# A change to a kernel

A Trainium2 kernel in raw Bass. Each change is traced through the code before it is run; then its result is given, and at the end why.

## The inputs

From the reference program:

~~~python
D_MODEL = 1024
BATCH = 1
SEQ = 256
DEPTH = 1
CTX_LEN = 256
GRID_W = 64
D_RNN = 1024
RNN_HEADS = 4
RNN_HEAD_DIM = D_RNN // RNN_HEADS
CONV_W = 4
LRU_C = 8.0
D_POOL = 1024
POOL_WINDOWS = (2, 4, 8, 16)
POOL_GROUP = D_POOL // len(POOL_WINDOWS)
IN_COLS = 2 * D_RNN + D_POOL + 2 * D_MODEL
N_EXPERTS = 32
TOP_K = 4
D_FF = 1024
SWIGLU_LIMIT = 7.0
SWIGLU_ALPHA = 1.702
EPS = 1e-6
kernel_name = 'hybrid_rglru_pool_moe_block'
_drawn_inputs = setup_inputs
def setup_inputs(seed: int = 0) -> dict:
    key = jax.random.key(seed)
    ks = iter(jax.random.split(key, 40))
    f32 = jnp.float32
    L = DEPTH
    def nrm(shape, scale):
        return jax.random.normal(next(ks), shape, f32) * scale
    def gain(shape):
        return 1.0 + 0.05 * jax.random.normal(next(ks), shape, f32)
    u = jax.random.uniform(next(ks), (L, 2, D_RNN), f32, minval=0.9, maxval=0.999)
    a0 = u ** (1.0 / LRU_C)
    lam = jnp.log(a0) - jnp.log1p(-a0)
    return {
        'x': nrm((BATCH, SEQ, D_MODEL), 1.0),
        'c': nrm((BATCH, D_MODEL), 1.0),
        'ctx': nrm((BATCH, CTX_LEN, D_MODEL), 1.0),
        'c_ctx': nrm((D_MODEL,), 1.0),
        'w_mod': nrm((L, D_MODEL, 6 * D_MODEL), 0.5 * D_MODEL ** -0.5),
        'b_mod': nrm((L, 6 * D_MODEL), 0.02),
        'norm_pre_mix': gain((L, D_MODEL)),
        'norm_post_mix': gain((L, D_MODEL)),
        'norm_pre_ffn': gain((L, D_MODEL)),
        'norm_post_ffn': gain((L, D_MODEL)),
        'w_in': nrm((L, D_MODEL, IN_COLS), D_MODEL ** -0.5),
        'conv_w': nrm((L, CONV_W, D_RNN), CONV_W ** -0.5),
        'conv_b': nrm((L, D_RNN), 0.02),
        'lru_wa': nrm((L, 2, RNN_HEADS, RNN_HEAD_DIM, RNN_HEAD_DIM), RNN_HEAD_DIM ** -0.5),
        'lru_ba': nrm((L, 2, D_RNN), 0.02),
        'lru_wx': nrm((L, 2, RNN_HEADS, RNN_HEAD_DIM, RNN_HEAD_DIM), RNN_HEAD_DIM ** -0.5),
        'lru_bx': nrm((L, 2, D_RNN), 0.02),
        'lru_lambda': lam,
        'pool_w': nrm((L, len(POOL_WINDOWS), POOL_GROUP, POOL_GROUP), POOL_GROUP ** -0.5),
        'pool_scale': 1.0 + 0.1 * jax.random.normal(next(ks), (L, D_POOL), f32),
        'w_rnn_proj': nrm((L, D_RNN, D_MODEL), D_RNN ** -0.5),
        'w_pool_proj': nrm((L, D_POOL, D_MODEL), D_POOL ** -0.5),
        'w_out': nrm((L, D_MODEL, D_MODEL), D_MODEL ** -0.5),
        'router_w': nrm((L, D_MODEL, N_EXPERTS), D_MODEL ** -0.5),
        'router_b': nrm((L, N_EXPERTS), 0.01),
        'exp_w1': nrm((L, N_EXPERTS, D_MODEL, 2 * D_FF), D_MODEL ** -0.5),
        'exp_b1': nrm((L, N_EXPERTS, 2 * D_FF), 0.02),
        'exp_w2': nrm((L, N_EXPERTS, D_FF, D_MODEL), D_FF ** -0.5),
        'exp_b2': nrm((L, N_EXPERTS, D_MODEL), 0.02),
    }
def setup_inputs(seed=0):
    import zlib
    import numpy as np
    out = dict(_drawn_inputs(seed))
    spreads = {}
    factors = {'norm_post_ffn': 4.13, 'lru_ba': 8.0, 'lru_bx': 8.0, 'exp_b1': 8.0, 'exp_b2': 8.0}
    for name, (base, spread) in spreads.items():
        noise = np.random.default_rng([zlib.crc32(name.encode()), seed]).standard_normal(out[name].shape)
        drawn = base * np.exp(spread * noise) if base else spread * noise
        out[name] = __import__('jax').numpy.asarray(drawn.astype(out[name].dtype))
    for name, factor in factors.items():
        out[name] = (out[name] * factor).astype(out[name].dtype)
    return out
~~~

## The kernel

This version passes the check below. Parts that the changes do not touch are left out, as marked.

~~~python
from contextlib import ExitStack
import numpy as np
import concourse.bass as bass
from concourse import mybir
F32 = mybir.dt.float32
I32 = mybir.dt.int32
U32 = mybir.dt.uint32
ALU = mybir.AluOpType
ACT = mybir.ActivationFunctionType
AX = mybir.AxisListType
ds = bass.ds
P = 128
D = 1024
KT = D // P
SEQ = 256
CTX = 256
TOK = CTX + SEQ
# ... lines 18 to 36 left out
EPS = 1e-6
LIMIT = 7.0
ALPHA = 1.702
CHUNK = 256
CW = KT * CHUNK
BANK = 512
HALF = 512
NSLOT = 18
# ... lines 45 to 51 stand in the diff
RING_CHUNKS = 4 + 2 * HEADS + 4 + 12 + 1 + 8
GM_SLOTS = [ROWS_AT, M2, XC, XC + 1]
GM_AT = [0, 1, 0, 1, 0, 1, 0, 2, 3, 0, 2, 3, 0, 2, 3, 0]
GM_EARLY = 7
ROWS1 = [("c", 8), ("c_ctx", 8), ("norm_pre_mix", 8), ("norm_post_mix", 8), ("norm_pre_ffn", 8),
         ("norm_post_ffn", 8), ("b_mod", 48), ("conv_w", 32)]
ROWS2 = [("conv_b", 8), ("lru_ba", 16), ("lru_bx", 16), ("lru_lambda", 16), ("pool_scale", 8)]
COL = {}
for _rows, _base in ((ROWS1, 0), (ROWS2, P)):
    _at = _base
    for _name, _n in _rows:
        COL[_name] = _at
        _at += _n
# ... lines 65 to 71 stand in the diff
    for kind in ("gg", "mr", "mp"):
        plan += [(kind, c, "A") for c in range(4)]
    plan += [("pw", g, "A") for g in range(4)]
    plan += [("rs", n, "A") for n in range(8)]
    plan += [("pp", c, "V") for c in range(4)]
    plan += [("rp", c, "V") for c in range(4)]
    for t in range(TT):
        plan += [("vt", 2 * t, "A"), ("vt", 2 * t + 1, "V"), ("lg", t, "V"), ("rk", t, "V")]
    return plan
def build(nc, I, out):
    ctx = ExitStack()
    with ctx:
        def sb(name, shape, dt=F32):
            return ctx.enter_context(nc.sbuf_tensor(name, shape, dt))
        def sem(name):
            return ctx.enter_context(nc.semaphore(name))
        arena = sb("arena", [P, NSLOT * CW])
        def slot(n, w=CW):
            return arena[:, n * CW:n * CW + w]
        vtokb = sb("vtokb", [P, 2048])
        x1b = sb("x1b", [P, 2048])
        temps = sb("temps", [P, 4096])
# ... lines 94 to 98 left out
        psum = [ctx.enter_context(nc.psum_tensor(f"bank{b}", [P, BANK], F32)) for b in range(8)]
        ident = sb("ident", [P, P])
        ones = sb("ones", [P, P])
# ... lines 102 to 108 left out
        vecT = sb("vecT", [P, NVEC])
        modT = sb("modT", [P, 32])
        sT = sb("sT", [P, 32 * KT])
        small = sb("small", [P, 160])
        lamw = sb("lamw", [P, 8 * 16])
        amod = sb("amod", [P, 2 * KT])
        stat = sb("stat", [P, 32])
# ... lines 116 to 124 left out
        xin = arena[:, XC * CW:(XC + 2) * CW].rearrange("p (t d) -> p t d", t=4)
        xc = arena[:, XC * CW:(XC + 2) * CW].rearrange("p (j t) -> p j t", j=KT)
        uT = arena[:, UT * CW:(UT + 2) * CW].rearrange("p (j t) -> p j t", j=KT)
        m1 = temps[:, 0:2048]
        m2 = slot(M2)
        ypT = temps[:, 2048:4096].rearrange("p (j t) -> p j t", j=KT)
        mgT = m1.rearrange("p (j t) -> p j t", j=KT)
        hT = vtokb[:, :].rearrange("p (j t) -> p j t", j=KT)
        gT = x1b[:, :].rearrange("p (j t) -> p j t", j=KT)
        x1 = x1b[:, :].rearrange("p (t d) -> p t d", t=TT)
        vtok = vtokb[:, :].rearrange("p (t d) -> p t d", t=TT)
# ... lines 136 to 142 stand in the diff
        ACC_ROWS = [("g1", "sh2"), ("sc2", "g2")]
        o = WIN * CW
        GP = 2 * ROWS * PROW
        xpp = arena[:, o:o + 4 * GP].rearrange("p (g r q) -> p g r q", g=4, q=PROW)
        winA = arena[:, o + 4 * GP:o + 5 * GP].rearrange("p (r q) -> p r q", q=PROW)
        winB = arena[:, o + 5 * GP:o + 6 * GP].rearrange("p (r q) -> p r q", q=PROW)
        CP = CTX + CONV - 1
        xrp = RB[:, 0:4 * CP].rearrange("p (b s t) -> p b s t", b=2, s=2)
        def tmp(n):
            a = TMP * CW + n * 1024
            return arena[:, a:a + 1024].rearrange("p (j t) -> p j t", j=2)
# ... lines 154 to 187 left out
        xg = temps[:, 0:512].rearrange("p (h j c) -> p h j c", h=2, j=4)
        xgt = temps[:, 512:1024]
        actT = temps[:, 1024:1536].rearrange("p (h j c) -> p h j c", h=2, j=4)
        yS = temps[:, 1536:2048]
        glu, sg, lin, actf = (temps[:, 2048 + q * HALF:2560 + q * HALF] for q in range(4))
        mout = temps[:, 0:2048].rearrange("p (t d) -> p t d", t=TT)
        wo_w = [slot(n).rearrange("p (k n) -> p k n", k=2) for n in OUT_SLOTS]
# ... lines 195 to 204 stand in the diff
        modrow_ready, coef_read, wo_landed, wo_done = (
            sem(n) for n in ("modrow_ready", "coef_read", "wo_landed", "wo_done"))
        mout_ready = sem("mout_ready")
        cnt_done, cnt_read = sem("cnt_done"), sem("cnt_read")
        ct_done, ct_read = sem("ct_done"), sem("ct_read")
        brow_landed, rows_ready = sem("brow_landed"), sem("rows_ready")
        bsel_ready, xgt_ready, xT_done, xg_ready = sem("bsel_ready"), sem("xgt_ready"), sem("xT_done"), sem("xg_ready")
        actT_done, actT_ready = sem("actT_done"), sem("actT_ready")
        out_written = sem("out_written")
        consts_ready, pads_ready = sem("consts_ready"), sem("pads_ready")
        job_done = sem("job_done")
        read_act, read_dve = sem("read_act"), sem("read_dve")
# ... lines 217 to 223 stand in the diff
        merged_ready = sem("merged_ready")
        ssq2_ready, var2, root2, x1_ready, v_ready, ssq3_ready, var3, root3 = (
            sem(n) for n in ("ssq2_ready", "var2", "root2", "x1_ready", "v_ready", "ssq3_ready", "var3", "root3"))
        neg_max, exps_ready, mask_ready, comb_ready = (
            sem(n) for n in ("neg_max", "exps_ready", "mask_ready", "comb_ready"))
        table_ready, table_done, items_ready = sem("table_ready"), sem("table_done"), sem("items_ready")
        sel_ready, selw_ready, gather_done = sem("sel_ready"), sem("selw_ready"), sem("gather_done")
        glu_ready, sig_ready, act_ready = sem("glu_ready"), sem("sig_ready"), sem("act_ready")
        spread_done, gt_ready, y_ready, scatter_done = (
            sem(n) for n in ("spread_done", "gt_ready", "y_ready", "scatter_done"))
        ssq4_ready, var4, root4, out_ready = sem("ssq4_ready"), sem("var4"), sem("root4"), sem("out_ready")
        act_warm = sem("act_warm")
        act_chain, dve_chain, pool_chain, tail_chain = sem("act_chain"), sem("dve_chain"), sem("pool_chain"), sem("tail_chain")
        plan = front_plan()
        number, reads = {}, {"A": 0, "V": 0}
        read_at = []
        for kind, n, reader in plan:
# ... lines 241 to 248 left out
        def bank_of(kind, n):
            return psum[TAIL_BANK.get((kind, n), 4 + number[kind, n] % 4)]
        def read_of(kind, n):
            reader, count = read_at[number[kind, n]]
            return (read_act if reader == "A" else read_dve), count
        def cols(w, c):
            return w[:, c * CHUNK:(c + 1) * CHUNK].rearrange("(k p) n -> p k n", p=P)
        w_in, w_mod = I["w_in"][0], I["w_mod"][0]
# ... lines 257 to 263 stand in the diff
                c = [(I[w][0, d, h].rearrange("(k p) n -> p k n", p=P), q * 512)
                     for q, w in enumerate(("lru_wa", "lru_wx"))]
            elif kind in ("gg", "xp", "mr", "mp"):
                c = [(cols(w_in, {"gg": 4, "xp": 8, "mr": 12, "mp": 16}[kind] + n), 0)]
            elif kind == "pw" and n == 0:
                c = [(I["pool_w"][0].rearrange("g (k p) n -> p g k n", p=P), 0)]
            elif kind in ("rp", "pp"):
                c = [(cols(I[{"rp": "w_rnn_proj", "pp": "w_pool_proj"}[kind]][0], n), 0)]
# ... lines 272 to 278 left out
        def chunk_of(kind, n):
            return slot(RING_SLOTS[chunk_no[kind, n] % RING])
        def chunk_used(n):
# ... lines 282 to 287 stand in the diff
        NF = len(chunks)
        assert NF == RING_CHUNKS
        assert [chunk_no["rp", c] % RING for c in range(4)] == [1, 2, 3, 0]
# ... lines 291 to 306 left out
        def load_vectors(eng, names):
            for name, n in names:
                src = I[name]
                while len(src.shape) > 1:
                    src = src.rearrange({2: "a b -> (a b)", 3: "a b c -> (a b c)"}[len(src.shape)])
                src = src.rearrange("(r q) -> r q", q=P)
                c = COL[name]
                o = c // P * P
                eng.dma_start(vstage[c - o:c - o + n, o:o + P], src).then_inc(vecs_landed, 16)
        def xrows(src):
            return src.broadcast_to([P, src.shape[-1]])
        block = ctx.enter_context(nc.Block())
        @block.sync
        def _(sp):
# ... lines 321 to 334 stand in the diff
                    dst = arena[:, at + o:at + o + w]
                    if len(src.shape) == 4:
                        dst = dst.rearrange("p (g k n) -> p g k n", g=src.shape[1], k=src.shape[2])
                    else:
                        dst = dst.rearrange("p (k n) -> p k n", k=src.shape[1])
                    sp.dma_start(dst, src).then_inc(ring_landed[n % RING], 16)
                if n == chunk_no["mr", 3]:
                    sp.wait_ge(lru_done, 2 * HEADS)
                    for g, c in (("g1", 2), ("sh2", 3), ("sc2", 4), ("g2", 5)):
                        sp.dma_start(brow[g], xrows(I["b_mod"][0:1, c * D:(c + 1) * D])).then_inc(brow_landed, 16)
                    for g, name in (("g1", "norm_post_mix"), ("sc2", "norm_pre_ffn"), ("g2", "norm_post_ffn")):
                        sp.dma_start(nrow[g], xrows(I[name])).then_inc(brow_landed, 16)
                if n == chunk_no["pp", 2]:
                    sp.wait_ge(job_done, number["mp", 3] + 1)
                    load_expert(0, 0, 0)
                if n == chunk_no["pp", 3]:
                    sp.wait_ge(job_done, number["pw", 3] + 1)
                    load_expert(0, 0, 1)
                if n == chunk_no["rp", 0]:
                    sp.wait_ge(job_done, number["rs", 7] + 1)
# ... lines 355 to 357 left out
            sp.wait_ge(rows_ready, 1)
            load_expert(0, 0, 2)
            load_expert(0, 0, 3)
            sp.wait_ge(*chunk_used(chunk_no["rp", 1]))
            sp.wait_ge(*chunk_used(chunk_no["rp", 2]))
            load_expert(0, 0, 4)
            sp.wait_ge(*chunk_used(chunk_no["rp", 3]))
            load_expert(0, 0, 5)
            sp.dma_start(x1, I["x"][0].rearrange("(t p) d -> p t d", p=P)).then_inc(xres_landed, 16)
            sp.wait_ge(wo_done, 2 * TT)
            load_expert(1, 1, 0)
            load_expert(1, 1, 1)
            sp.wait_ge(ssq3_ready, TT)
            sp.wait_ge(v_ready, TT)
            load_expert(1, 1, 2)
            sp.dma_start(b2s, I["exp_b2"][0]).then_inc(b2_landed, 16)
            for q in range(1, E - 1):
                if q == FETCHED:
                    sp.wait_ge(items_ready, 1)
                e = q if q < FETCHED else sp.value_load(tabE[0:1, q + (q > TWICE):q + (q > TWICE) + 1], min_val=0, max_val=E - 1)
                for c in range(CPI):
                    n = q * CPI + c - WSLOTS
                    if n >= 0:
                        sp.wait_ge(w_used, place_done(n // CPI) * CPI + n % CPI + 1)
                        load_expert(q, e, c)
            last_item = sp.value_load(more[0:1, 0:1], min_val=0, max_val=MORE - 1) + (NP - 1)
            with sp.Fori(NP - 1, last_item + 1) as i:
                e = sp.value_load(tabE[0:1, ds(i, 1)], min_val=0, max_val=E - 1)
                for c in range(CPI):
                    sp.wait_ge(w_used, (i - 1) * CPI + (c + 1))
                    load_expert(E - 2, e, c)
            for t in range(TT):
                for half in range(2):
                    r = slice(half * HALF, (half + 1) * HALF)
                    sp.wait_ge(out_ready, 2 * t + half + 1)
                    sp.dma_start(out[0, t * P:(t + 1) * P, r], x1[:, t, r]).then_inc(out_written, 16)
            sp.wait_ge(out_written, 16 * 2 * TT)
        @block.gpsimd
        def _(pool):
            g = nc.gpsimd
            chain = [0]
            def link(ins):
# ... lines 400 to 407 stand in the diff
            link(g.memset(ones[:, :], 1.0))
            g.affine_select(out=ident[:, :], in_=ident[:, :], compare_op=ALU.not_equal, fill=1.0, base=0,
                            pattern=[[-1, P]], channel_multiplier=1)
            g.affine_select(out=upper[:, :], in_=upper[:, :], compare_op=ALU.is_gt, fill=0.0, base=0,
                            pattern=[[1, P]], channel_multiplier=-1).then_inc(consts_ready, 1)
# ... lines 413 to 419 left out
            link(g.tensor_copy(jcol[:, :], iotaI[:, 0:1]))
            g.memset(xrp[:, :, :, 0:2], 0.0)
            g.memset(xrp[:, :, :, CP - 1:CP], 0.0).then_inc(consts_ready, 1)
# ... lines 423 to 429 stand in the diff
                    pool.wait_ge(lru_done, 2 * HEADS)
                if q in GM_AT[:n]:
                    pool.wait_ge(gm_done, max(m for m in range(n) if GM_AT[m] == q) + 1)
                pool.dma_start(slot(GM_SLOTS[q]), w_mod[k * P:(k + 1) * P, (h + 1) * CW:(h + 2) * CW]).then_inc(gm_landed[q], 16)
            unit = ident[:, :].rearrange("p (q e) -> p e q", q=4)
            def bias_rows_of(e):
                one = unit[:, ds(e, 1), :].rearrange("p a q -> p q a").broadcast_to([P, 4, SLOTS])
# ... lines 437 to 451 left out
        def _(pe):
            mm = nc.tensor.matmul
            job = [0]
            def start_job(kind, n):
                m = job[0]
                if (kind, n) in TAIL_BANK:
                    if (kind, n) in BANK_AFTER:
                        pe.wait_ge(*read_of(*BANK_AFTER[kind, n]))
# ... lines 460 to 462 left out
                if m >= 4:
                    reader, count = read_at[m - 4]
                    pe.wait_ge(read_act if reader == "A" else read_dve, count)
                return psum[4 + m % 4]
            def end_job(ins):
                job[0] += 1
                ins.then_inc(job_done, 1)
            def arrive(kind, n):
                c = chunk_no[kind, n]
                pe.wait_ge(ring_landed[c % RING], landed[c])
                return chunk_of(kind, n)
# ... lines 474 to 482 left out
            def first_bias():
                pe.wait_ge(late_landed, 16 * 6)
                pe.wait_ge(bsel_ready, 1)
                pe.wait_ge(*read_of("vt", 0))
                bank_read(4)
                bias_products()
            def bias_products():
                for q in range(4):
                    h = q % 2
                    r = slice(q * E, (q + 1) * E)
# ... lines 493 to 507 stand in the diff
                if kind == "lru":
                    h, d = n // 2, n % 2
                    w = arrive("lru", n)[:, 0:1024].rearrange("p (q k n) -> p q k n", q=2, k=2)
                    if d == 0:
                        pe.wait_ge(conv_done, 2 * h + 2)
# ... lines 513 to 519 stand in the diff
                                last = mm(psum[2 * q + j][:, :], w[:, q, k, j * P:(j + 1) * P],
# ... lines 521 to 549 stand in the diff
                    if kind == "rp" and n == 0:
                        pe.wait_ge(yrnn_ready, 1)
                    if kind == "pp" and n == 0:
                        pe.wait_ge(read_act, read_at[number["pw", 3]][1])
                    w = arrive(kind, n).rearrange("p (k n) -> p k n", k=KT)
                    src = {"rp": gT, "pp": ypT}.get(kind, uT[:, :, CTX:TOK])
# ... lines 556 to 591 left out
                elif kind == "lg":
                    if n == 0:
                        wo(1, 1, 2, 6)
                        pe.wait_ge(late_landed, 16 * 6)
                    if n == 1:
                        fill(b, FILL[1])
                    pe.wait_ge(read_act, read_at[number["vt", 2 * n]][1])
                    pe.wait_ge(read_dve, read_at[number["vt", 2 * n + 1]][1])
# ... lines 600 to 607 left out
                elif kind == "rk":
# ... lines 609 to 613 left out
                    mm(psum[2][:, 0:E], ones[:, :], mask[:, 1, :], start=False, stop=True).then_inc(cnt_done, 1)
            def turn_weights():
                pe.wait_ge(comb_ready, 1)
                pe.wait_ge(*read_of("vt", 2))
# ... lines 618 to 710 left out
            pe.wait_ge(*read_of("vt", 3))
# ... lines 712 to 718 left out
                item(i)
            item(last_item, last=True)
            scatter(last_item)
# ... lines 722 to 728 stand in the diff
                ins.then_inc(act_chain, 1)
                act.wait_ge(act_chain, chain[0])
# ... lines 731 to 764 stand in the diff
                if j >= 2:
                    act.wait_ge(conv_done, j - 1)
                a.activation(xrp[:, j % 2, :, 2:2 + CTX], b[:, :].rearrange("p (s t) -> p s t", s=2),
                             ACT.Copy).then_inc(read_act, 1)
# ... lines 769 to 771 left out
            for s in range(2 * HEADS):
# ... lines 773 to 782 left out
                for j in range(2):
                    c = d * KT + 2 * h + j
                    a.activation(tnh[:, j, :], thr[:, j, :], ACT.Tanh, bias=lamw[:, 96 + c:97 + c],
                                 scale=lamw[:, 96 + c:97 + c])
                    ins = a.activation(dec[:, j, :], thr[:, j, :], ACT.Exp, bias=lamw[:, 112 + c:113 + c],
                                       scale=lamw[:, 112 + c:113 + c])
                link(ins)
                a.activation(rt, tnh, ACT.Sqrt).then_inc(coef_ready, 1)
                if s < 4:
                    take_xr(s + 4)
                else:
# ... lines 794 to 798 left out
                    ins.then_inc(read_act, 1)
            for c in range(4):
                b = job_of("gg", c)
                a.activation(x1b[:, c * 512:(c + 1) * 512], b[:, :], ACT.Copy).then_inc(read_act, 1)
            act.wait_ge(read_act, read_at[number["gg", 3]][1])
            a.activation(x1b[:, :], x1b[:, :], ACT.Gelu_apprx_tanh).then_inc(gelu_ready, 1)
            for kind, dst in (("mr", m1), ("mp", m2)):
                if kind == "mp":
                    act.wait_ge(gm_done, GM_EARLY)
                for c in range(4):
                    b = job_of(kind, c)
                    a.activation(dst[:, c * 512:(c + 1) * 512], b[:, :], ACT.Tanh, scale=0.5).then_inc(read_act, 1)
            for gi in range(4):
                b = job_of("pw", gi)
                for j in range(2):
                    c = COL["pool_scale"] + 2 * gi + j
                    ins = a.activation(ypT[:, 2 * gi + j, :], b[:, j * SEQ:(j + 1) * SEQ], ACT.Copy,
                                       scale=vecT[:, c:c + 1])
                ins.then_inc(read_act, 1)
            for n in range(8):
                b = job_of("rs", n)
                r = row[ACC_ROWS[n // 4][n % 4 // 2]]
                a.activation(r[:, n % 2 * HALF:(n % 2 + 1) * HALF], b[:, :], ACT.Copy).then_inc(read_act, 1)
            a.activation(stat[:, 16:18], ones[:, 0:2], ACT.Sqrt).then_inc(act_warm, 1)
            act.wait_ge(act_warm, 1)
            act.wait_ge(merged_ready, 4)
            def square_mix(t, h):
                act.wait_ge(wo_done, 2 * t + h + 1)
                a.activation(scratch[:, h * HALF:(h + 1) * HALF], psum[2 * t + h][:, :], ACT.Square, scale=0.5,
                             accum_out=small[:, 64 + 2 * t + h:65 + 2 * t + h]).then_inc(ssq2_ready, 1)
                act.wait_ge(ssq2_ready, 2 * t + h + 1)
            def roots(t):
                act.wait_ge(var2, t + 1)
                a.activation(stat[:, 16 + t:17 + t], stat[:, 14 + t:15 + t], ACT.Sqrt).then_inc(root2, 1)
                act.wait_ge(x1_ready, t + 1)
                a.activation(scratch[:, :], x1[:, t, :], ACT.Square,
                             accum_out=stat[:, 20 + t:21 + t]).then_inc(ssq3_ready, 1)
                act.wait_ge(ssq3_ready, t + 1)
                act.wait_ge(var3, t + 1)
                a.activation(stat[:, 24 + t:25 + t], stat[:, 22 + t:23 + t], ACT.Sqrt).then_inc(root3, 1)
            def take_turned(t):
                b = job_of("vt", 2 * t)
                a.activation(vT[:, 0:4, t * P:(t + 1) * P], b[:, :].rearrange("p (j t) -> p j t", j=4),
                             ACT.Copy).then_inc(read_act, 1)
# ... lines 843 to 850 left out
            for t in range(TT):
                act.wait_ge(neg_max, t + 1)
                a.activation(ew[:, t, :], mx[:, t, 0:TOPK], ACT.Exp, bias=stat[:, 28 + t:29 + t],
                             accum_out=stat[:, 30 + t:31 + t]).then_inc(exps_ready, 1)
            def take_tokens(n):
                act.wait_ge(gather_done, n + 1)
                b = psum[3] if isinstance(n, int) and n == 0 else psum[6]
                a.activation(xgt, b[:, :], ACT.Copy).then_inc(xgt_ready, 1)
                act.wait_ge(xT_done, n + 1)
                b = psum[1] if isinstance(n, int) and n == 0 else psum[4]
                a.activation(xg, b[:, :].rearrange("p (j h c) -> p h j c", j=4, h=2), ACT.Copy).then_inc(xg_ready, 1)
            def item(i, last=False):
                act.wait_ge(glu_ready, i + 1)
                a.activation(sg, glu, ACT.Sigmoid, scale=ALPHA).then_inc(sig_ready, 1)
# ... lines 865 to 867 left out
                a.activation(gt, psum[5][:, 0:SEQ], ACT.Copy).then_inc(gt_ready, 1)
                if last:
                    a.activation(small[:, 40:42], ones[:, 0:2], ACT.Sqrt).then_inc(act_warm, 1)
                act.wait_ge(w_used, i * CPI + CPI)
                a.activation(yS, psum[6][:, :], ACT.Copy).then_inc(y_ready, 1)
# ... lines 873 to 880 left out
            def square_out(t, half):
# ... lines 882 to 885 left out
                a.activation(glu, psum[2 * t + half][:, :], ACT.Square,
                             accum_out=small[:, 32 + n:33 + n]).then_inc(ssq4_ready, 1)
                act.wait_ge(ssq4_ready, 2 * t + (1 if half else 2))
            def root_out(t):
                act.wait_ge(var4, t + 1)
                a.activation(small[:, 40 + t:41 + t], small[:, 38 + t:39 + t], ACT.Sqrt).then_inc(root4, 1)
# ... lines 892 to 899 left out
        def _(dve):
            v = nc.vector
            chain = [0]
            def link(ins):
                chain[0] += 1
                ins.then_inc(dve_chain, 1)
                dve.wait_ge(dve_chain, chain[0])
            def job_of(kind, n):
                dve.wait_ge(job_done, number[kind, n] + 1)
                return bank_of(kind, n)
            def col(name, n=0, w=1):
                return vecT[:, COL[name] + n:COL[name] + n + w]
            b = job_of("vec", 0)
            v.tensor_copy(vecT[:, :], b[:, 0:NVEC]).then_inc(read_dve, 1)
            dve.wait_ge(read_dve, 1)
            lam = col("lru_lambda", 0, 16)
# ... lines 916 to 921 stand in the diff
            cc = vecT[:, 0:16].rearrange("p (s k) -> p s k", s=2)
# ... lines 923 to 955 stand in the diff
            link(v.tensor_tensor(L(1), L(1), L(3), ALU.mult))
            link(v.tensor_tensor(L(3), L(1), L(1), ALU.mult))
            link(v.tensor_scalar(L(0), L(3), 1.0 / 15, 1.0 / 13, ALU.mult, ALU.add))
# ... lines 959 to 962 left out
            link(v.tensor_scalar(L(2), L(2), 0.0, None, ALU.max))
            link(v.tensor_tensor(L(0), L(0), L(2), ALU.add))
            v.tensor_scalar(L(4), col("lru_ba", 0, 16), 0.5, None, ALU.mult)
# ... lines 966 to 971 stand in the diff
                x = xrp[:, j % 2]
                link(v.tensor_scalar(o, x[:, :, 0:CTX], col("conv_w", j), col("conv_b", j), ALU.mult, ALU.add))
                for w in range(1, CONV):
                    ins = v.scalar_tensor_tensor(o, x[:, :, w:w + CTX], col("conv_w", w * KT + j), o,
# ... lines 976 to 992 left out
            for s in range(2 * HEADS):
# ... lines 994 to 1014 left out
                if d:
                    link(ins)
                    for j in range(2):
                        q = 2 * h + j
                        ins = v.tensor_tensor(hT[:, q, :], hT[:, q, :], hs[:, j, CTX:TOK][:, ::-1], ALU.add)
# ... lines 1020 to 1034 left out
            for gi in range(4):
                dve.wait_ge(read_act, read_at[number["xp", gi]][1])
# ... lines 1037 to 1058 left out
            dve.wait_ge(read_act, read_at[number["rs", 7]][1])
            dve.wait_ge(brow_landed, 16 * 7)
            for g in ("g1", "sh2", "sc2", "g2"):
                ins = v.tensor_tensor(row[g], row[g], brow[g], ALU.add)
# ... lines 1063 to 1067 left out
            for c in range(4):
                r = slice(c * 512, (c + 1) * 512)
                if c == 0:
                    dve.wait_ge(read_act, read_at[number["mp", 3]][1])
                b = job_of("pp", c)
                v.scalar_tensor_tensor(m2[:, r], m2[:, r], 1.0, b[:, :], ALU.add, ALU.mult).then_inc(read_dve, 1)
            for c in range(4):
                r = slice(c * 512, (c + 1) * 512)
                b = job_of("rp", c)
                v.scalar_tensor_tensor(m1[:, r], m1[:, r], 1.0, b[:, :], ALU.add, ALU.mult).then_inc(read_dve, 1)
                dve.wait_ge(read_dve, read_at[number["rp", c]][1])
# ... lines 1079 to 1094 left out
            def tokens_of(t):
                dve.wait_ge(ssq2_ready, 2 * t + 2)
                link(v.tensor_tensor(stat[:, 12 + t:13 + t], small[:, 64 + 2 * t:65 + 2 * t], small[:, 65 + 2 * t:66 + 2 * t], ALU.add))
                v.tensor_scalar(stat[:, 14 + t:15 + t], stat[:, 12 + t:13 + t], 1.0 / D, EPS, ALU.mult, ALU.add).then_inc(var2, 1)
# ... lines 1099 to 1107 left out
                v.tensor_scalar(stat[:, 22 + t:23 + t], stat[:, 20 + t:21 + t], 1.0 / D, EPS, ALU.mult, ALU.add).then_inc(var3, 1)
# ... lines 1109 to 1125 left out
            def take_rank(t):
                b = job_of("rk", t)
                dve.wait_ge(mask_ready, t + 1)
                ins = v.scalar_tensor_tensor(rank_v[:, t, :], b[:, 0:E], 1.0, mask[:, t, :], ALU.add, ALU.mult)
# ... lines 1130 to 1147 left out
            for t in range(TT):
                wb = ew[:, t, :].rearrange("p (k e) -> p k e", e=1).broadcast_to([P, TOPK, E])
                ins = v.tensor_tensor(ohw[:, t], oh[:, t], wb, ALU.mult)
# ... lines 1151 to 1175 left out
            for r in range(3):
                ins = v.scalar_tensor_tensor(posr[:, r, :], exc, float(r + 1), ovr[:, r, :], ALU.add, ALU.mult)
            link(ins)
            for q, vals in enumerate((ecol, rcol)):
                ins = v.scalar_tensor_tensor(look[:, q, :], posr.rearrange("p r e -> p (r e)"), jcol[0:MORE, 0:1],
# ... lines 1181 to 1269 left out
~~~

## The check

Each version is built for the chip and then run in the instruction-level simulator with its race detector on. The run must end, and the outputs must be finite and agree with the reference within bounds. A version can fail by a data race, a semaphore race, a deadlock, NaN or inf, wrong values, a read of memory that it has not written, or a refusal by the build. The simulator fills memory that was never written with NaN and refuses most reads of bytes that still belong to an earlier tile.

## Change 1, to the kernel above

~~~diff
--- before.py
+++ after.py
@@ -45,7 +45,7 @@
 ACC, TMP, WIN, UT, XC, M2, ROWS_AT = 0, 2, 6, 8, 10, 16, 17
 RING_SLOTS = [12, 13, 14, 15]
 RING = len(RING_SLOTS)
-MOD_SLOTS = RING_SLOTS + [ACC, ACC + 1, TMP, TMP + 1]
+MOD_SLOTS = [ACC, ACC + 1, TMP, TMP + 1, M2, ROWS_AT, TMP + 2, TMP + 3]
 OUT_SLOTS = [XC, XC + 1, ACC, ACC + 1]
 PAIRS = [UT, WIN, TMP, TMP + 2, RING_SLOTS[2], RING_SLOTS[0], XC, ACC, M2]
 WSLOTS = len(PAIRS)
@@ -65,7 +65,7 @@
 NVEC = P + 64
 def front_plan():
     plan = [("vec", 0, "V")]
-    plan += [("xt", k, "VA"[k % 2]) for k in range(KT)]
+    plan += [("xt", n, "VA"[n % 2]) for n in range(2 * 4)]
     plan += [("xr", j, "A") for j in range(4)]
     for s in range(2 * HEADS):
         plan += [("lru", s, None), ("xr", s + 4, "A") if s < 4 else ("xp", s - 4, "A")]
@@ -136,7 +136,8 @@
         mG = temps[:, 2048:4096].rearrange("p (t d) -> p t d", t=TT)
         vT = temps[:, 0:2048].rearrange("p (j t) -> p j t", j=KT)
         scratch = slot(M2, D)
-        modrow = temps[:, 0:HALF]
+        modrow = [temps[:, g * 256:(g + 1) * 256] for g in range(2)]
+        modw = [slot(n).rearrange("p (k n) -> p k n", k=4) for n in MOD_SLOTS]
         iotaI = nc.alloc_sbuf_tensor_at("iotaI", [P, 512], I32, offset=RB_at)
         acc = [slot(ACC), slot(ACC + 1)]
         row = {"g1": slot(ROWS_AT, D), "sc2": arena[:, ROWS_AT * CW + D:(ROWS_AT + 1) * CW], "sh2": b2buf[:, :], "g2": g2row[:, :]}
@@ -195,10 +196,11 @@
         bselq = bsel[:, :].rearrange("p (q c) -> p q c", q=4)
         ring_landed = [sem(f"ring_landed{r}") for r in range(RING)]
         expert_landed = [sem(f"expert_landed{n}") for n in range(WSLOTS)]
-        vecs_landed, tokens_landed, late_landed = sem("vecs_landed"), sem("tokens_landed"), sem("late_landed")
+        vecs_landed, late_landed = sem("vecs_landed"), sem("late_landed")
+        tokens_landed = [sem(f"tokens_landed{t}") for t in range(4)]
         xres_landed, b2_landed = sem("xres_landed"), sem("b2_landed")
         w_used = sem("w_used")
-        mod_landed = [sem(f"mod_landed{n}") for n in range(KT)]
+        mod_landed = [sem(f"mod_landed{n}") for n in range(4)]
         gm_landed = [sem(f"gm_landed{q}") for q in range(4)]
         mod_used, mod_turned, gm_done, uT_act, uT_dve = (
             sem(n) for n in ("mod_used", "mod_turned", "gm_done", "uT_act", "uT_dve"))
@@ -217,7 +219,7 @@
         ssq_ready, rstd_var, rstd_root, tok_scaled = sem("ssq_ready"), sem("rstd_var"), sem("rstd_root"), sem("tok_scaled")
         silu_th, silu_ready = sem("silu_th"), sem("silu_ready")
         lam_abs, lam_exp, lru_consts = sem("lam_abs"), sem("lam_exp"), sem("lru_consts")
-        mod_ready = sem("mod_ready")
+        mod_ready, rows_used = sem("mod_ready"), sem("rows_used")
         conv_done = sem("conv_done")
         gates_done, gates_read, coef_ready, lru_done = sem("gates_done"), sem("gates_read"), sem("coef_ready"), sem("lru_done")
         gelu_ready, yrnn_ready, pool_ready = sem("gelu_ready"), sem("yrnn_ready"), sem("pool_ready")
@@ -257,7 +259,9 @@
         chunks, chunk_no = [], {}
         for kind, n, _ in plan:
             c = None
-            if kind == "xr" and n % 2 == 0:
+            if kind == "xr" and n < 2:
+                c = [(w_in[n * HALF:(n + 1) * HALF, 0:HALF].rearrange("(k p) n -> p k n", p=P), 0)]
+            elif kind == "xr" and n >= 4 and n % 2 == 0:
                 c = [(cols(w_in, n // 2), 0)]
             elif kind == "lru":
                 h, d = n // 2, n % 2
@@ -282,6 +286,10 @@
             kind, m = next(key for key, c in chunk_no.items() if c == n)
             if kind == "lru":
                 return gates_done, m + 1
+            if kind == "xr" and m == 0:
+                return rows_used, 1
+            if kind == "xr" and m == 1:
+                return job_done, number["xr", 3] + 1
             if kind in ("xr", "pw"):
                 m += {"xr": 1, "pw": 3}[kind]
             return job_done, number[kind, m] + 1
@@ -321,14 +329,21 @@
             def load_expert(q, e, c):
                 s = (q * CPI + c) % WSLOTS
                 sp.dma_start((w1_at if c < 4 else w2_at)[s], expert_src(e, c)).then_inc(expert_landed[s], 16)
-            load_vectors(sp, (ROWS1 + ROWS2)[0::2])
-            for k in range(KT):
-                sp.dma_start(slot(MOD_SLOTS[k]), w_mod[k * P:(k + 1) * P, 0:CW]).then_inc(mod_landed[k], 16)
+            def load_mod(g):
+                for n in range(2 * g, 2 * g + 2):
+                    r = slice(n % 2 * HALF, (n % 2 + 1) * HALF)
+                    for w in range(2):
+                        o = w * D + g * HALF
+                        sp.dma_start(modw[2 * n + w], w_mod[r, o:o + HALF].rearrange("(k p) n -> p k n", p=P)).then_inc(
+                            mod_landed[n], 16)
+            for t in range(4):
+                src = I["ctx" if t < 2 else "x"][0, t % 2 * P:(t % 2 + 1) * P, :]
+                sp.dma_start(xin[:, t, :], src).then_inc(tokens_landed[t], 16)
             for n, parts in enumerate(chunks):
+                if n < 2:
+                    load_mod(n)
                 if n >= RING:
                     sp.wait_ge(*chunk_used(n - RING))
-                else:
-                    sp.wait_ge(mod_used, n + 1)
                 at = RING_SLOTS[n % RING] * CW
                 for src, o in parts:
                     w = int(np.prod(src.shape)) // P
@@ -400,8 +415,6 @@
                 chain[0] += 1
                 ins.then_inc(pool_chain, 1)
                 pool.wait_ge(pool_chain, chain[0])
-            pool.dma_start(xin[:, 0:2, :], I["ctx"][0].rearrange("(t p) d -> p t d", p=P)).then_inc(tokens_landed, 16)
-            pool.dma_start(xin[:, 2:4, :], I["x"][0].rearrange("(t p) d -> p t d", p=P)).then_inc(tokens_landed, 16)
             g.memset(ident[:, :], 0.0)
             g.memset(upper[:, :], 1.0)
             g.memset(sT[:, :], 0.0)
@@ -423,7 +436,7 @@
             xz = xpp[:, :, :, :].rearrange("p g r q -> p (g r) q")
             g.memset(xz[:, :, 0:PAD], 0.0)
             g.memset(xz[:, :, PAD + ROW:PROW], 0.0).then_inc(pads_ready, 1)
-            pool.wait_ge(mod_used, KT)
+            pool.wait_ge(mod_used, 2 * KT)
             for n in range(16):
                 k, h, q = n // 2, n % 2, GM_AT[n]
                 if n == GM_EARLY:
@@ -493,15 +506,26 @@
                     mm(psum[4 + q // 2][h * SLOTS:(h + 1) * SLOTS, :], bselq[r, q, :], b1r[r, :], start=True, stop=False)
             def bank_read(b):
                 pe.wait_ge(*read_of(*max((key for key in number if bank_of(*key) is psum[b]), key=lambda key: number[key])))
-            def mod_columns(k0, k1):
-                if k0 == 0:
-                    pe.wait_ge(silu_ready, 1)
-                for k in range(k0, k1):
-                    pe.wait_ge(mod_landed[k], 16)
-                    for q in range(4):
-                        last = mm(psum[0][32 * q:32 * q + 32, :], sT[:, 32 * k:32 * k + 32],
-                                  slot(MOD_SLOTS[k])[:, q * HALF:(q + 1) * HALF], start=(k == 0), stop=(k == KT - 1))
+            def mod_columns(g):
+                for k in range(KT):
+                    n = 2 * g + k // 4
+                    pe.wait_ge(mod_landed[n], 32)
+                    for q in range(2):
+                        for w in range(2):
+                            c = 32 * (2 * q + w)
+                            cols_q = modw[2 * n + w][:, k % 4, :].rearrange("p (j q n) -> p q j n", j=2, q=2)[:, q]
+                            last = mm(psum[2 * g][c:c + 32, 0:256], sT[:, 32 * k:32 * k + 32], cols_q,
+                                      start=(k == 0), stop=(k == KT - 1))
                     last.then_inc(mod_used, 1)
+            def turn_mod(g):
+                pe.wait_ge(modrow_ready, g + 1)
+                for j in range(2):
+                    last = nc.tensor.transpose(psum[2 * g + 1][:, j * P:(j + 1) * P], modrow[g][:, j * P:(j + 1) * P], ident[:, :])
+                last.then_inc(mod_turned, 1)
+            def xr_rows(j, k):
+                pe.wait_ge(uT_act if k % 2 else uT_dve, k // 2 + 1)
+                w = chunk_of("xr", k // 4).rearrange("p (k n) -> p k n", k=4)
+                return mm(bank_of("xr", j)[:, :], w[:, k % 4, j * P:(j + 1) * P], uT[:, k, :], start=(k == 0), stop=(k == KT - 1))
             pe.wait_ge(consts_ready, 1)
             pe.wait_ge(vecs_landed, 16 * 13)
             for kind, n, _ in plan:
@@ -513,7 +537,7 @@
                     if n:
                         pe.wait_ge(gates_read, n)
                     else:
-                        pe.wait_ge(mod_ready, 1)
+                        pe.wait_ge(mod_ready, 2)
                     for q in range(2):
                         for j in range(2):
                             for k in range(2):
@@ -521,29 +545,47 @@
                                           xc[:, 2 * h + k, :], start=(k == 0), stop=(k == 1))
                     last.then_inc(gates_done, 1)
                     continue
-                if kind == "xt" and n == 0:
-                    mod_columns(0, 4)
-                    pe.wait_ge(tok_scaled, 4)
+                if kind == "xt" and n % 2 == 0:
+                    pe.wait_ge(tok_scaled, n // 2 + 1)
                 if kind == "xr" and n == 0:
-                    mod_columns(4, KT)
-                    pe.wait_ge(modrow_ready, 1)
+                    pe.wait_ge(silu_ready, 1)
+                    mod_columns(0)
+                    turn_mod(0)
+                    arrive("xr", 0)
                     for j in range(4):
-                        last = nc.tensor.transpose(psum[1][:, j * P:(j + 1) * P], modrow[:, j * P:(j + 1) * P], ident[:, :])
-                    last.then_inc(mod_turned, 1)
+                        pe.wait_ge(*read_of("xt", 4 + j))
+                    for k in range(4):
+                        for j in range(3):
+                            xr_rows(j, k)
+                    mod_columns(1)
+                    xr_rows(3, 0)
+                    xr_rows(3, 1)
+                    turn_mod(1)
+                    xr_rows(3, 2)
+                    xr_rows(3, 3).then_inc(rows_used, 1)
+                    arrive("xr", 1)
+                    for k in range(4, KT):
+                        for j in range(4):
+                            last = xr_rows(j, k)
+                            if k == KT - 1:
+                                end_job(last)
+                    continue
+                if kind == "xr" and n < 4:
+                    continue
                 b = start_job(kind, n)
                 if kind == "vec":
                     nc.tensor.transpose(b[:, 0:P], vstage[:, 0:P], ident[:, :])
                     end_job(nc.tensor.transpose(b[:, P:P + 64], vstage[0:64, P:2 * P], ident[0:64, 0:64]))
                 elif kind == "xt":
-                    for t in range(4):
-                        last = nc.tensor.transpose(b[:, t * P:(t + 1) * P], xin[:, t, n * P:(n + 1) * P], ident[:, :])
+                    t, q = n // 2, n % 2
+                    for j in range(4):
+                        k = 4 * q + j
+                        last = nc.tensor.transpose(b[:, j * P:(j + 1) * P], xin[:, t, k * P:(k + 1) * P], ident[:, :])
                     end_job(last)
                 elif kind == "xr":
                     w = arrive("xr", n - n % 2).rearrange("p (k n) -> p k n", k=KT)
                     j = n % 2
                     for k in range(KT):
-                        if n == 0:
-                            pe.wait_ge(uT_act if k % 2 else uT_dve, k // 2 + 1)
                         last = mm(b[:, :], w[:, k, j * P:(j + 1) * P], uT[:, k, :], start=(k == 0), stop=(k == KT - 1))
                     end_job(last)
                 elif kind in ("xp", "gg", "mr", "mp", "rp", "pp"):
@@ -722,7 +764,7 @@
         @block.scalar
         def _(act):
             a = nc.scalar
-            load_vectors(act, (ROWS1 + ROWS2)[1::2])
+            load_vectors(act, ROWS1 + ROWS2)
             chain = [0]
             def link(ins):
                 chain[0] += 1
@@ -731,34 +773,40 @@
             def job_of(kind, n):
                 act.wait_ge(job_done, number[kind, n] + 1)
                 return bank_of(kind, n)
-            act.wait_ge(read_dve, 1)
-            a.activation(small[:, 0:16], vecT[:, 0:16], ACT.Tanh, scale=0.5).then_inc(silu_th, 1)
-            act.wait_ge(lam_abs, 1)
-            a.activation(lamw[:, 16:32], lamw[:, 0:16], ACT.Exp, scale=-1.0).then_inc(lam_exp, 1)
-            act.wait_ge(tokens_landed, 32)
+            act.wait_ge(consts_ready, 1)
+            a.activation(small[:, 100:102], ones[:, 0:2], ACT.Sqrt)
             for t in range(4):
-                ins = a.activation(tmp(6).rearrange("p j t -> p (j t)"), xin[:, t, :], ACT.Square, accum_out=stat[:, t:t + 1])
-                ins.then_inc(ssq_ready, 1)
+                act.wait_ge(tokens_landed[t], 16)
+                a.activation(temps[:, 2048:3072], xin[:, t, :], ACT.Square, accum_out=stat[:, t:t + 1]).then_inc(ssq_ready, 1)
                 act.wait_ge(ssq_ready, t + 1)
             act.wait_ge(rstd_var, 1)
             a.activation(stat[:, 8:12], stat[:, 4:8], ACT.Sqrt).then_inc(rstd_root, 1)
+            act.wait_ge(read_dve, 1)
+            a.activation(small[:, 0:16], vecT[:, 0:16], ACT.Tanh, scale=0.5).then_inc(silu_th, 1)
+            for t in range(4):
+                b = job_of("xt", 2 * t + 1)
+                a.activation(uT[:, 4:8, t * P:(t + 1) * P], b[:, :].rearrange("p (j t) -> p j t", j=4),
+                             ACT.Copy).then_inc(read_act, 1)
+            act.wait_ge(lam_abs, 1)
+            a.activation(lamw[:, 16:32], lamw[:, 0:16], ACT.Exp, scale=-1.0).then_inc(lam_exp, 1)
+            for g in range(2):
+                act.wait_ge(mod_ready, g + 1)
+                if g:
+                    act.wait_ge(read_act, read_at[number["xt", 7]][1])
+                else:
+                    act.wait_ge(read_dve, read_at[number["xt", 6]][1])
+                for k in range(4 * g + 1, 4 * g + 4, 2):
+                    for s in range(2):
+                        m = 1 - s
+                        u = uT[:, k, s * CTX:(s + 1) * CTX]
+                        c = 8 * g + 2 * k + m
+                        ins = a.activation(u, u, ACT.Identity, bias=modT[:, c:c + 1], scale=amod[:, 2 * k + m:2 * k + m + 1])
+                    ins.then_inc(uT_act, 1)
             for q in range(4):
                 act.dma_start(b1r[q * E:(q + 1) * E, :], I["exp_b1"][0][:, q * HALF:(q + 1) * HALF]).then_inc(late_landed, 16)
             act.dma_start(rw[:, :].rearrange("p (k e) -> p k e", k=KT),
                           I["router_w"][0].rearrange("(k p) e -> p k e", p=P)).then_inc(late_landed, 16)
             act.dma_start(rb[:, :], I["router_b"].broadcast_to([P, E])).then_inc(late_landed, 16)
-            for k in range(1, KT, 2):
-                b = job_of("xt", k)
-                a.activation(uT[:, k, :], b[:, :], ACT.Copy).then_inc(read_act, 1)
-            act.wait_ge(mod_ready, 1)
-            for k in range(1, KT, 2):
-                act.wait_ge(read_act, read_at[number["xt", k]][1])
-                for s in range(2):
-                    m = 1 - s
-                    u = uT[:, k, s * CTX:(s + 1) * CTX]
-                    ins = a.activation(u, u, ACT.Identity, bias=modT[:, 2 * k + m:2 * k + m + 1],
-                                       scale=amod[:, 2 * k + m:2 * k + m + 1])
-                ins.then_inc(uT_act, 1)
             act.wait_ge(consts_ready, 2)
             def take_xr(j):
                 b = job_of("xr", j)
@@ -916,6 +964,12 @@
             L = lambda n: lamw[:, 16 * n:16 * n + 16]
             link(v.tensor_scalar(L(2), lam, -1.0, None, ALU.mult))
             v.tensor_tensor(L(0), L(2), lam, ALU.max).then_inc(lam_abs, 1)
+            dve.wait_ge(ssq_ready, 4)
+            v.tensor_scalar(stat[:, 4:8], stat[:, 0:4], 1.0 / D, EPS, ALU.mult, ALU.add).then_inc(rstd_var, 1)
+            dve.wait_ge(rstd_root, 1)
+            link(v.reciprocal(stat[:, 8:12], stat[:, 8:12]))
+            for t in range(4):
+                v.tensor_scalar(xin[:, t, :], xin[:, t, :], stat[:, 8 + t:9 + t], None, ALU.mult).then_inc(tok_scaled, 1)
             dve.wait_ge(silu_th, 1)
             st = sT[:, :].rearrange("p (k s) -> p s k", s=32)[:, 0:2, :]
             dve.wait_ge(consts_ready, 1)
@@ -923,33 +977,34 @@
             th = small[:, 0:16].rearrange("p (s k) -> p s k", s=2)
             link(v.scalar_tensor_tensor(st, th, 1.0, cc, ALU.add, ALU.mult))
             v.tensor_scalar(st, st, 0.5, None, ALU.mult).then_inc(silu_ready, 1)
-            dve.wait_ge(ssq_ready, 4)
-            v.tensor_scalar(stat[:, 4:8], stat[:, 0:4], 1.0 / D, EPS, ALU.mult, ALU.add).then_inc(rstd_var, 1)
-            dve.wait_ge(rstd_root, 1)
-            link(v.reciprocal(stat[:, 8:12], stat[:, 8:12]))
             for t in range(4):
-                v.tensor_scalar(xin[:, t, :], xin[:, t, :], stat[:, 8 + t:9 + t], None, ALU.mult).then_inc(tok_scaled, 1)
-            for k in range(0, KT, 2):
-                b = job_of("xt", k)
-                v.tensor_copy(uT[:, k, :], b[:, :]).then_inc(read_dve, 1)
-            dve.wait_ge(mod_used, KT)
-            v.tensor_copy(modrow, psum[0][:, :]).then_inc(modrow_ready, 1)
-            dve.wait_ge(mod_turned, 1)
-            bm = col("b_mod", 0, 16).rearrange("p (q j s) -> p q j s", q=4, s=1).broadcast_to([P, 4, 4, 2])
-            link(v.tensor_tensor(modT[:, :].rearrange("p (q j s) -> p q j s", q=4, s=2),
-                                 psum[1][:, :].rearrange("p (j q s) -> p q j s", j=4, q=4)[:, :, :, 0:2], bm, ALU.add))
-            am = amod[:, :].rearrange("p (k s) -> p k s", s=2)
-            gb = col("norm_pre_mix", 0, 8).rearrange("p (k s) -> p k s", s=1).broadcast_to([P, KT, 2])
-            v.scalar_tensor_tensor(am, modT[:, 16:32].rearrange("p (k s) -> p k s", s=2), 1.0, gb,
-                                   ALU.add, ALU.mult).then_inc(mod_ready, 1)
-            dve.wait_ge(mod_ready, 1)
-            for k in range(0, KT, 2):
-                for s in range(2):
-                    m = 1 - s
-                    u = uT[:, k, s * CTX:(s + 1) * CTX]
-                    ins = v.tensor_scalar(u, u, amod[:, 2 * k + m:2 * k + m + 1], modT[:, 2 * k + m:2 * k + m + 1],
-                                          ALU.mult, ALU.add)
-                ins.then_inc(uT_dve, 1)
+                b = job_of("xt", 2 * t)
+                v.tensor_copy(uT[:, 0:4, t * P:(t + 1) * P], b[:, :].rearrange("p (j t) -> p j t", j=4)).then_inc(read_dve, 1)
+            def take_mod(g):
+                dve.wait_ge(mod_used, (g + 1) * KT)
+                v.tensor_copy(modrow[g], psum[2 * g][:, 0:256]).then_inc(modrow_ready, 1)
+                dve.wait_ge(mod_turned, g + 1)
+                mt = modT[:, 16 * g:16 * g + 16].rearrange("p (w k s) -> p w k s", w=2, k=4)
+                bm = col("b_mod", 0, 16).rearrange("p (w k s) -> p w k s", w=2, s=1)[:, :, 4 * g:4 * g + 4, :].broadcast_to(
+                    [P, 2, 4, 2])
+                link(v.tensor_tensor(mt, psum[2 * g + 1][:, 0:256].rearrange("p (k w s) -> p w k s", k=4, w=2)[:, :, :, 0:2],
+                                     bm, ALU.add))
+                am = amod[:, 8 * g:8 * g + 8].rearrange("p (k s) -> p k s", s=2)
+                gb = col("norm_pre_mix", 4 * g, 4).rearrange("p (k s) -> p k s", s=1).broadcast_to([P, 4, 2])
+                v.scalar_tensor_tensor(am, mt[:, 1], 1.0, gb, ALU.add, ALU.mult).then_inc(mod_ready, 1)
+                dve.wait_ge(mod_ready, g + 1)
+                if g:
+                    dve.wait_ge(read_act, read_at[number["xt", 7]][1])
+                else:
+                    dve.wait_ge(read_dve, read_at[number["xt", 6]][1])
+                for k in range(4 * g, 4 * g + 4, 2):
+                    for s in range(2):
+                        m = 1 - s
+                        u = uT[:, k, s * CTX:(s + 1) * CTX]
+                        c = 8 * g + 2 * k + m
+                        ins = v.tensor_scalar(u, u, amod[:, 2 * k + m:2 * k + m + 1], modT[:, c:c + 1], ALU.mult, ALU.add)
+                    ins.then_inc(uT_dve, 1)
+            take_mod(0)
             dve.wait_ge(lam_exp, 1)
             link(v.tensor_scalar(L(3), L(1), 2.0, None, ALU.add))
             link(v.reciprocal(L(3), L(3)))
@@ -966,6 +1021,7 @@
             v.tensor_scalar(L(5), col("lru_bx", 0, 16), 0.5, None, ALU.mult)
             v.tensor_scalar(L(6), L(0), 2.0, None, ALU.mult)
             v.tensor_scalar(L(7), L(0), -4.0, None, ALU.mult).then_inc(lru_consts, 1)
+            take_mod(1)
             def conv(j):
                 dve.wait_ge(read_act, read_at[number["xr", j]][1])
                 o = xc[:, j, :].rearrange("p (s t) -> p s t", s=2)
~~~

### Trace

1. Hunks in order.
- `MOD_SLOTS` becomes slots [0, 1, 2, 3, 16, 17, 4, 5], off the ring.
- Jobs `xt` are renumbered by (token tile, half).
- `modrow` becomes two 256-wide views of `temps`; `modw` is added as [P, 4, 512] slot views.
- `tokens_landed` becomes four semaphores, `mod_landed` goes from eight to four, `rows_used` is new.
- Chunks `xr` 0 and 1 become row halves of `w_in`; `chunk_used` gets two cases.
- SP loads tokens, `load_mod(g)` and chunks 0 to 3 without `mod_used`.
- Pool loses its token loads and waits `mod_used` 16.
- PE gets `mod_columns(g)`, `turn_mod(g)`, `xr_rows`, and a joint block for xr 0 to 3.
- ACT loads all vectors, squares into `temps[:, 2048:3072]`, takes odd `xt`, and modulates in two groups.
- DVE scales tokens before silu, takes even `xt`, and runs `take_mod(0)` and `take_mod(1)`.

2. Slots. Is any new mod slot occupied or reused too soon? Tokens are in `xin`, slots 10 and 11. `uT` is 8 and 9, the ring is 12 to 15, and `WIN` is 6 and 7 with pads. The mod weights take 0 to 5, 16 and 17, all disjoint from these. Slots 17 and 16 are `GM_SLOTS[0]` and `[1]`; Pool loads them after `pool.wait_ge(mod_used, 2 * KT)`, and `mod_columns` increments 8 times per group, 16 in all. Slots 2 to 5 are the `tmp` views of the LRU stage; the gate values come from PE products issued after `pe.wait_ge(mod_ready, 2)`. The lines that first write `tmp` are left out; the gates they depend on follow all mod reads in PE order.

3. Mod loads. g=0 gives n=0, 1; g=1 gives n=2, 3. For n=3, w=1: rows 512:1024, columns 1536:2048, into `modw[7]`. The source is [P, 4, 512], as is the slot. Two DMAs add 16 each and PE waits 32, the full sum, so partial completions of either cannot satisfy it.

4. Do columns keep their meaning? `cols_q` takes columns j*256 + q*128 + n, an operand [P, 2, 128] of 256 elements for an output [32, 256]. Partitions stay in dim 0. Whether the builder objects to differing rank is not shown; the counts agree. Feature tile is 4g + 2j + q. Output rows are 32*(2q + w) + s, columns j*128 + n. After transposing, the free index is j*128 + q*64 + w*32 + s, that is (2j+q)*64 + w*32 + s. The DVE view `(k w s)` with k=4, w=2 reads exactly that. Each matmul fills one quadrant of bank 2g; the Trainium skill's PSUM page makes the clear region bank by quadrant, so four `start` groups in one bank do not clear each other.

5. Is `modT` indexed consistently? Group g writes 16g + 8w + 2(k-4g) + s. The shift (w=0) is at 8g + 2k + m, which is `c`. For k=5, m=1, g=1: 19, against 16 + 2 + 1 = 19. `amod` group g begins at 8g, and 2k+m for k=5 is 11 = 8 + 2 + 1. Bias slices `4 * g:4 * g + 4` and `col("norm_pre_mix", 4 * g, 4)` match the tiles. Shapes are [P, 2, 4, 2] and [P, 4, 2] on all operands.

6. Transposed tokens. Job xt n has t=n//2, q=n%2; n=5 handles t=2, tiles 4 to 7. Its result lands in `uT[:, 4:8, 256:384]` by ACT; even jobs fill `uT[:, 0:4, ...]` by DVE. The t loops cover jobs 0 to 7. Numbers are 1 to 8, banks 5, 6, 7, 4, 5, 6, 7, 4. xt3 (m=4) waits the `vec` read, and xt4 (m=5) waits the read of xt0. Counts: DVE reaches 5 at xt6, ACT 4 at xt7, both in plan order.

7. Cross-engine accesses on `uT`. ACT modulates k=1, 3, which DVE wrote: `act.wait_ge(read_dve, read_at[number["xt", 6]][1])` holds it. DVE modulates k=4, 6, which ACT wrote: `dve.wait_ge(read_act, read_at[number["xt", 7]][1])` holds it. The own-tile cases, DVE k=0, 2 and ACT k=5, 7, also wait on their own counter. PE waits for k=0: `uT_dve` 1, k=3: `uT_act` 2, k=4: `uT_dve` 3, k=7: `uT_act` 4; each engine gives two increments per group, four in total.

8. The joint xr block. xr 0 to 3 are numbers 9 to 12, banks 5, 6, 7, 4. Waiting `read_of("xt", 4 + j)` covers xt4 to xt7, the last users of 5, 6, 7, 4. Each bank opens once at k=0 and closes at k=7, so interleaving four banks harms none. `end_job` runs for j=0, 1, 2, 3, making `job[0]` 13; xr4 then waits `read_at[9]`, ACT's read of xr0. n=1 to 3 `continue` before `start_job`.

9. Weights of those rows. Chunk 0 is xr0, 1 is xr1, 2 is lru0, 3 is xr4. xr chunks are 0, 1, 4, 6, still four, so the total stays 37. Chunk 4 reuses ring slot 0 after `rows_used` 1, given by `xr_rows(3, 3)`, the last reader of chunk 0. The TensorE page states matmuls complete in program order, so j<3 is done as well. Chunk 5 waits for xr3's job, number 12, value 13, the last reader of chunk 1. Later xr4 uses `cols(w_in, 2)`, columns 512:768, right for xr4 and xr5.

10. Circular waits? ACT: consts, tokens, squares, `rstd_var`. DVE gives that after the vec job, `lam_abs` and `ssq_ready` 4. DVE then waits `rstd_root`, scales, and waits `silu_th`, which ACT issues after the root and `read_dve` 1. DVE makes silu and takes even xt jobs, while ACT takes odd ones. PE does `mod_columns(0)` and waits `modrow_ready` 1 from `take_mod(0)`. DVE releases `mod_ready` 1, modulates, then waits `lam_exp`, which ACT issued before its `mod_ready` wait. PE runs rows k<4 and `mod_columns(1)`, DVE reaches `take_mod(1)` after the lambda work, PE turns, and `mod_ready` 2 frees the second group. SP's first four chunks wait on nothing. Every wait is reached.

11. Banks 0 to 3. `take_mod(1)` reads banks 2 and 3 before `mod_ready` 2, and lru 0 waits for 2. `turn_mod` fills columns 0:256, all that is read; the four quadrants of bank 2g are fully written over 256 columns before the 128-partition copy.

12. Remaining items. The vector loads number 8 + 5 = 13, matching `16 * 13`. `xin` is overwritten by scaling only after `ssq_ready` 4, and by `conv` only after an xr read, later than all transposes. Square scratch reuse waits `ssq_ready` each trip. `ones` is written before `consts_ready` 1. Where `vstage` stands and whether hidden code uses `small[:, 100:102]` is left out; no printed line conflicts. Semaphore count: +3, -4, +1, no growth.

13. Weighing. No fault follows from the printed lines. The riskiest new access is modulation of `uT` tiles written by the other engine, closed by the crossed `read_dve`/`read_act` waits for xt6 and xt7. Residual doubt is the 3-D moving operand and the hidden aliases of `temps`. The forecast is a pass.

Verdict before the run: it passes the check (chance of passing: 88 in 100).

### Result

The version passed the check. It also gave the right result on a Trainium2 chip.

## Why change 1 passed

A near version deadlocked:

~~~text
DeadlockException: Deadlock detected!
simulate(): machine quiescent with 14 timeline(s) still parked — deadlock:
  The program has branches, so an instruction said to be still to come may never run.
  Core 0: SP is stuck at I-74 (DMACopy, kernel.py:353): rows_used (Sem168) is 1 and must be >= 2. Everything found on this core that adds to it has run; PE I-2308 (Matmult, kernel.py:526) is the last in program order.
  Core 0: ACT is stuck at I-6043 (EventSemaphore, just before kernel.py:825): gates_done (Sem170) is 2 and must be >= 3. PE I-2393 (Matmult, kernel.py:542) would 
~~~

From that version to this one:

~~~diff
--- before.py
+++ after.py
@@ -287,6 +287,8 @@
             if kind == "lru":
                 return gates_done, m + 1
-            if kind == "xr" and m < 2:
-                return rows_used, m + 1
+            if kind == "xr" and m == 0:
+                return rows_used, 1
+            if kind == "xr" and m == 1:
+                return job_done, number["xr", 3] + 1
             if kind in ("xr", "pw"):
                 m += {"xr": 1, "pw": 3}[kind]
~~~

The easiest place to break was ring reuse. In the joint block four jobs each read both chunk 0 and chunk 1, where the other printed jobs each read at most a single chunk, so `chunk_used` needs a release that really occurs. Chunk 0 has one: `xr_rows(3, 3).then_inc(rows_used, 1)`, issued after every other read of that chunk. Nothing else printed increments `rows_used`, so its final value is 1. Chunk 1 is last read at k=7, j=3, and that matmul ends xr3's job. The return `job_done, number["xr", 3] + 1` asks for 12 + 1 = 13, which the four `end_job(last)` calls reach after nine earlier jobs.

The near version returned `rows_used, m + 1`, so for m=1 SP waited for 2. The message says exactly this: `rows_used` "is 1 and must be >= 2", and everything that adds to it has run. SP stops before loading chunk 5, the weights of lru 2. Lru 0 and lru 1 (chunks 2 and 4) had arrived, so `gates_done` stands at 2 and ACT waits for 3. The rule, from code and message, is that a wait's value must not exceed the increments its semaphore receives. The order of the reads rests on the TensorE page: matmuls complete in program order.

The trace in hindsight. The forecast was right. Step 9 decided it: chunk 4 waits `rows_used` 1, chunk 5 waits job value 13. Step 10 added that SP's first four chunks wait on nothing. Recounted: 37 chunks, 13 vector loads, `mod_used` 16, `uT` counts 1 to 4 in all, and index 19 for k=5 agree with the code. The pass settles the doubt of steps 4 and 13 about the [P, 2, 128] moving operand, which the build accepted and which gave right values on the chip. Step 2 rested partly on left-out lines for the first `tmp` writes, and step 12 on hidden uses of `vstage` and `small[:, 100:102]`; the run shows no conflict there.

To carry over. When a change merges several jobs that share ring chunks, match each chunk's release wait to an increment on its last reader, and count that the semaphore's total increments reach every value waited for.
